# A change to a kernel

A Trainium2 kernel in raw Bass. Each change is traced through the code before it is run; then its result is given, and at the end why.

## The inputs

From the reference program:

~~~python
D_MODEL = 1024
BATCH = 1
SEQ = 1024
DEPTH = 2
DEC_BATCH = 8
DEC_SEQ = 16
PAST_LEN = 256
CHUNK = 64
N_EVEN = (DEPTH + 1) // 2
N_ODD = DEPTH // 2
EPS = 1e-6
F32 = jnp.float32
FOX_HEADS = 8
FOX_HEAD_DIM = 64
FOX_WIDTH = FOX_HEADS * FOX_HEAD_DIM
FOX_QBLOCK = 128
FOX_F_BIAS = 4.0
ML_HEADS = 4
ML_HEAD_DIM = 128
ML_WIDTH = ML_HEADS * ML_HEAD_DIM
ML_CONV = 4
ML_F_BIAS = 3.0
GLA_HEADS = 4
GLA_DK = 128
GLA_DV = 256
GLA_KW = GLA_HEADS * GLA_DK
GLA_VW = GLA_HEADS * GLA_DV
GLA_RANK = 16
GLA_TAU = 16.0
D_FF = 4 * D_MODEL
EVEN_SPLITS = (FOX_WIDTH, FOX_WIDTH, FOX_WIDTH, FOX_HEADS,
               2 * ML_WIDTH, ML_WIDTH, ML_WIDTH, ML_HEADS, ML_HEADS)
EVEN_IN = 3 * FOX_WIDTH + FOX_HEADS + 4 * ML_WIDTH + 2 * ML_HEADS
ODD_SPLITS = (GLA_KW, GLA_KW, GLA_VW, GLA_VW, GLA_RANK)
ODD_IN = 2 * GLA_KW + 2 * GLA_VW + GLA_RANK
kernel_name = "fox_mlstm_gla_streaming_step"
_drawn_inputs = setup_inputs
def setup_inputs(seed: int = 0) -> dict:
    key = jax.random.key(seed)
    ks = iter(jax.random.split(key, 32))
    def nrm(shape, scale=1.0):
        return jax.random.normal(next(ks), shape, F32) * scale
    D = D_MODEL
    return {
        "x_prompt": nrm((BATCH, SEQ, D)),
        "x_sample": nrm((DEC_BATCH, DEC_SEQ, D)),
        "cache_fox_k": nrm((N_EVEN, DEC_BATCH, PAST_LEN, FOX_HEADS, FOX_HEAD_DIM)),
        "cache_fox_v": nrm((N_EVEN, DEC_BATCH, PAST_LEN, FOX_HEADS, FOX_HEAD_DIM)),
        "cache_fox_logf": jax.nn.log_sigmoid(FOX_F_BIAS + nrm((N_EVEN, DEC_BATCH, PAST_LEN, FOX_HEADS))),
        "state_mlstm_c": nrm((N_EVEN, DEC_BATCH, ML_HEADS, ML_HEAD_DIM, ML_HEAD_DIM), 0.5),
        "state_mlstm_n": nrm((N_EVEN, DEC_BATCH, ML_HEADS, ML_HEAD_DIM), 0.5),
        "state_mlstm_m": nrm((N_EVEN, DEC_BATCH, ML_HEADS)),
        "state_mlstm_conv": nrm((N_EVEN, DEC_BATCH, ML_CONV - 1, 2 * ML_WIDTH)),
        "state_gla_s": nrm((N_ODD, DEC_BATCH, GLA_HEADS, GLA_DK, GLA_DV)),
        "norm_mix": 1.0 + nrm((DEPTH, D), 0.05),
        "norm_ffn": 1.0 + nrm((DEPTH, D), 0.05),
        "norm_final": 1.0 + nrm((D,), 0.05),
        "w_in_even": nrm((N_EVEN, D, EVEN_IN), D ** -0.5),
        "b_fox_f": FOX_F_BIAS + nrm((N_EVEN, FOX_HEADS), 0.5),
        "conv_w_ml": nrm((N_EVEN, ML_CONV, 2 * ML_WIDTH), ML_CONV ** -0.5),
        "conv_b_ml": nrm((N_EVEN, 2 * ML_WIDTH), 0.02),
        "b_ml_i": nrm((N_EVEN, ML_HEADS), 0.1),
        "b_ml_f": ML_F_BIAS + nrm((N_EVEN, ML_HEADS), 0.5),
        "g_ml": 1.0 + nrm((N_EVEN, ML_WIDTH), 0.05),
        "w_in_odd": nrm((N_ODD, D, ODD_IN), D ** -0.5),
        "w_gla_a2": nrm((N_ODD, GLA_RANK, GLA_KW), GLA_RANK ** -0.5),
        "b_gla_a": nrm((N_ODD, GLA_KW), 0.02),
        "g_gla": 1.0 + nrm((N_ODD, GLA_VW), 0.05),
        "w_out": nrm((DEPTH, D, D), D ** -0.5),
        "w_ff1": nrm((DEPTH, D, D_FF), D ** -0.5),
        "w_ff2": nrm((DEPTH, D_FF, D), D_FF ** -0.5),
    }
def setup_inputs(seed=0):
    import zlib
    import numpy as np
    out = dict(_drawn_inputs(seed))
    spreads = {}
    factors = {'cache_fox_logf': 2.783, 'b_gla_a': 5.824, 'g_gla': 3.23}
    for name, (base, spread) in spreads.items():
        noise = np.random.default_rng([zlib.crc32(name.encode()), seed]).standard_normal(out[name].shape)
        drawn = base * np.exp(spread * noise) if base else spread * noise
        out[name] = __import__('jax').numpy.asarray(drawn.astype(out[name].dtype))
    for name, factor in factors.items():
        out[name] = (out[name] * factor).astype(out[name].dtype)
    return out
~~~

## The kernel

This version passes the check below. Parts that the changes do not touch are left out, as marked.

~~~python
from contextlib import ExitStack
import numpy as np
import concourse.bass as bass
from concourse import mybir
F32 = mybir.dt.float32
F32R = mybir.dt.float32r
ALU = mybir.AluOpType
ACT = mybir.ActivationFunctionType
AX = mybir.AxisListType
P = 128
D = 1024
KC = D // P
SEQ, NSEQ, STEP, PAST = 1024, 8, 16, 256
T = SEQ + NSEQ * STEP
NT = T // P
PT = SEQ // P
GN = T // 3
FH, FD = 8, 64
MH, MD = 4, 128
GH, GK, GV = 4, 128, 256
TAPS = 4
FF = 4 * D
SLAB = 2048
COLS = 256
EPS = 1e-6
BIG = 1e30
TAU = 16.0
LEVELS = [64, 32, 16, 8, 4, 2, 1]
UNIT = 4672
UPAD = 3 + SEQ + NSEQ * (STEP + 3)
E_FQ, E_FK, E_FV, E_FF, E_MQK, E_MV, E_MO, E_MI, E_MF = 0, 512, 1024, 1536, 1544, 2568, 3080, 3592, 3596
O_GQ, O_GK, O_GV, O_GG, O_GA = 0, 512, 1024, 2048, 3072
C_ID, C_MQ, C_MC, C_MB, C_ONE, C_MW, C_IND, C_C16, C_PAR = 0, 128, 256, 384, 512, 640, 880, 888, 904
C_N = 908
def constants():
    a, b = np.arange(P)[:, None], np.arange(P)[None, :]
    same = (a // STEP) == (b // STEP)
    c = np.zeros((P, C_N), np.float32)
    c[:, C_ID:C_ID + P] = np.eye(P)
    c[:, C_MQ:C_MQ + P] = np.where(b <= a, 0, -BIG)
    c[:, C_MC:C_MC + P] = np.where(a <= b, 0, -BIG)
    c[:, C_MB:C_MB + P] = np.where((a <= b) & same, 0, -BIG)
    c[:, C_ONE:C_ONE + P] = 1
    wide = np.full((P, 240), BIG, np.float32)
    wide[:, 112:128] = np.where(np.arange(STEP)[None, :] <= (np.arange(P) % STEP)[:, None], 0, BIG)
    c[:, C_MW:C_MW + 240] = wide
    c[:, C_IND:C_IND + 8] = (a // STEP) == np.arange(NSEQ)[None, :]
# ... lines 48 to 55 stand in the diff
    gmask[:, 7] = np.eye(P)
    later = np.zeros((P, 3, 384), np.float32)
    strict = (b < a).astype(np.float32)
    later[:, 0, 0:128] = strict
    later[:, 1, 0:128] = 1
    later[:, 1, 128:256] = strict
    later[:, 2, 0:256] = 1
    later[:, 2, 256:384] = strict * same
    return {"c_masks": c, "c_sel": sel.reshape(P, 1024), "c_levels": gmask.reshape(P, 1024),
            "c_later": later.reshape(P, 1152)}
def link(eng, sem, count, instruction):
    count[0] += 1
    instruction.then_inc(sem, 1)
    eng.wait_ge(sem, count[0])
def streaming_step(nc, i, o, scratch, park_mo, park_mv, park_gv, park_cb):
    ctx = ExitStack()
    with ctx:
        def sb(name, shape):
            return ctx.enter_context(nc.sbuf_tensor(name, shape, F32))
        def sem(name):
            return ctx.enter_context(nc.semaphore(name))
        at_units = -(-nc.sbuf_base // 32) * 32
        pairs = [sb(f"units{2 * q}", [P, 2 * UNIT]) for q in range(4)]
        pairs_r = [nc.alloc_sbuf_tensor_at(f"units{2 * q}_r", [P, 2 * UNIT], F32R, offset=at_units + q * 8 * UNIT)
                   for q in range(4)]
        def span(start, end, of=pairs):
            q = start // (2 * UNIT)
            assert end <= (q + 1) * 2 * UNIT
            return of[q][:, start - q * 2 * UNIT:end - q * 2 * UNIT]
        raw = sb("raw", [P, 2, SLAB])
        at_split = -(-nc.sbuf_base // 32) * 32
# ... lines 87 to 93 stand in the diff
        at_glrow = -(-nc.sbuf_base // 32) * 32
        glrow = sb("glrow", [P, T])
        glrow_r = nc.alloc_sbuf_tensor_at("glrow_r", [P, T], F32R, offset=at_glrow)
        small = sb("small", [P, 992])
        at_junk = -(-nc.sbuf_base // 32) * 32
        junk256 = sb("junk256", [P, GV])[:, :]
        junk256_r = nc.alloc_sbuf_tensor_at("junk256_r", [P, GV], F32R, offset=at_junk)
        FKST = sb("key_rows", [P, 512])[:, :]
        ps = ctx.enter_context(nc.psum_tensor("ps", [P, 8, 512], F32))
        used = [0]
        def few(n):
            used[0] += n
            assert used[0] <= 992
            return small[:, used[0] - n:used[0]]
        def unit(k, n=4608, at=0):
            return span(k * UNIT + at, k * UNIT + at + n)
        def fm(k, chunks=4):
            return unit(k, chunks * T).rearrange("p (c t) -> p c t", c=chunks)
        def tm(k, width):
            return unit(k, NT * width).rearrange("p (n w) -> p n w", n=NT)
        def mask(c, n=P):
            return masks[:, c:c + n]
        ident = mask(C_ID)
        convstate = few(KC * 27).rearrange("p (c n) -> p c n", c=KC)
        history = few(KC * 24).rearrange("p (c n) -> p c n", c=KC)
        params = few(56)
        gbias = few(3)
# ... lines 121 to 127 left out
        dve_own, act_own, pool_own = sem("dve_own"), sem("act_own"), sem("pool_own")
        raw_in = [sem("raw_in0"), sem("raw_in1")]
        hi_ready, lo_ready, slab_begun = sem("hi_ready"), sem("lo_ready"), sem("slab_begun")
        const_in, param_in, gate_in, odd_in = (
            sem(n) for n in ("const_in", "param_in", "gate_in", "odd_in"))
# ... lines 133 to 148 left out
        s_kt, s_kta, s_ktd, s_q, s_r, s_rows, s_s, s_mx, s_p, s_pt, s_pts, s_o, s_oev, s_ot, s_ott = (
            sem("s_" + n) for n in ("kt", "kta", "ktd", "q", "r", "rows", "s", "mx", "p", "pt", "pts", "o", "oev", "ot", "ott"))
# ... lines 151 to 153 left out
        m_rows, m_sk, m_dm, m_w, m_g, m_q, m_a, m_kw, m_o, m_num, m_sq, m_u, m_cn = (
            sem("m_" + n) for n in ("rows", "sk", "dm", "w", "g", "q", "a", "kw", "o", "num", "sq", "u", "cn"))
# ... lines 156 to 171 left out
        def columns(w, at):
            return w[:, at:at + COLS].rearrange("(k p) n -> p k n", p=P)
        def slabs_of(w, at, n):
            return [columns(w, at + COLS * c) for c in range(n)]
# ... lines 176 to 200 left out
        def hi_of(act, n, free=False):
# ... lines 202 to 204 left out
            act.activation(split[:, n % 2, 0, :], raw[:, n % 2, :], ACT.Copy).then_inc(hi_ready, 1)
        def lo_of(pool, n):
            pool.wait_ge(hi_ready, slabs_done(n, HI))
            pool.tensor_tensor(split[:, n % 2, 1, :], raw[:, n % 2, :], split[:, n % 2, 0, :], ALU.subtract).then_inc(lo_ready, 1)
# ... lines 209 to 211 left out
        def weights(n, part, k, c0, width, chunk=COLS):
            return split[:, n % 2, part, :].rearrange("p (k n) -> p k n", n=chunk)[:, k, c0:c0 + width]
# ... lines 214 to 228 left out
        def part(k):
            return span(k * UNIT, k * UNIT + NT * D, pairs_r).rearrange("p (c t) -> p c t", c=KC)
        def hidden(k):
            return span(k * UNIT, k * UNIT + 4 * T, pairs_r).rearrange("p (c t) -> p c t", c=4)
# ... lines 233 to 245 left out
        def norm_parts(k):
            if k == 0:
                return unit(6, 2048).rearrange("p (b d) -> p b d", b=2), unit(6, 1024, 2048), unit(6, 1024, 3072)
            return spare[:, :].rearrange("p (b d) -> p b d", b=2), glrow[:, 0:1024], sel.rearrange("p h t -> p (h t)")
# ... lines 250 to 257 left out
        def root_mean_square(act, own, junk, row, n):
            link(act, act_own, own, act.activation(junk, row, ACT.Square, scale=D ** -0.5, accum_out=ssum[:, n:n + 1]))
            act.activation(ssum[:, n:n + 1], ssum[:, n:n + 1], ACT.Sqrt, bias=eps).then_inc(sq_done, 1)
        def norm_act(act, own, between):
# ... lines 262 to 270 left out
            for n in range(NT):
                act.wait_ge(tr_ready, n + 1)
                act.activation(part(hi)[:, :, n * P:(n + 1) * P], two_banks(n), ACT.Copy).then_inc(norm_hi, 1)
# ... lines 274 to 285 left out
        def norm_dve(dve):
            hi, lo = norms[0][1:3]
            def low(n):
                t = slice(n * P, (n + 1) * P)
                dve.wait_ge(norm_hi, n + 1)
                dve.tensor_tensor(part(lo)[:, :, t], two_banks(n), part(hi)[:, :, t], ALU.subtract).then_inc(tr_taken, 1)
# ... lines 292 to 305 left out
        def tile_high(act, k, n):
            act.wait_ge(tr_ready, NT * k + n + 1)
            act.activation(part(norms[k][1])[:, :, n * P:(n + 1) * P], turn_banks(n), ACT.Copy).then_inc(norm_hi, 1)
        def tile_low(dve, k, n):
            t = slice(n * P, (n + 1) * P)
            dve.wait_ge(norm_hi, NT * k + n + 1)
            dve.tensor_tensor(part(norms[k][2])[:, :, t], turn_banks(n), part(norms[k][1])[:, :, t],
                              ALU.subtract).then_inc(tr_taken, 1)
# ... lines 314 to 380 left out
        def out_columns(layer, job):
            n, kind = OUT_JOBS[job]
            odd = (OUT0, OUT1)[layer] % 2
            at, width = {0: (COLS * odd, COLS), 1: (0, 2 * COLS), 2: (COLS * (1 - odd), COLS), 3: (2 * COLS, 2 * COLS)}[kind]
            return n, at, width
        def out_slots(layer):
            at = (6, 2)[layer] * UNIT
            return span(at, at + 4 * SLAB, pairs_r).rearrange("p (r a n) -> p r a n", r=2, a=2)
        def out_act(act, layer, sources, own):
            base = (OUT0, OUT1)[layer]
            for n in range(NT):
                t = slice(n * P, (n + 1) * P)
                if n == PT and not layer:
                    act.wait_ge(h_mix, NT)
                for c, src in enumerate(sources):
                    last = act.activation(part(0)[:, 4 * c:4 * c + 4, t], src[:, :, t], ACT.Copy)
# ... lines 397 to 405 left out
        def out_pool(pool, layer, between):
# ... lines 407 to 410 left out
            for m in (base + 2, base + 3):
                pool.wait_ge(hi_ready, slabs_done(m, HI))
                slot = out_slots(layer)[:, m % 2]
                pool.tensor_tensor(slot[:, 1], raw[:, m % 2, :], slot[:, 0], ALU.subtract).then_inc(lo_ready, 1)
            lo_of(pool, base + 4)
        def out_pe(pe, layer, between):
            h = part(0), part(4)
            base = (OUT0, OUT1)[layer]
            right = (split[:, :, :, :], out_slots(layer))
            def job(j):
                n, at, width = out_columns(layer, j)
# ... lines 422 to 429 left out
                regions = {0: base % 2, 1: slice(0, 2), 2: 1 - base % 2, 3: slice(0, 2)}[kind]
# ... lines 431 to 449 left out
        def out_dve(dve, layer, x, sources, between):
            def add(j):
# ... lines 452 to 454 left out
                n, at, width = out_columns(layer, j)
                xx = x[:, n, at:at + width]
                dve.tensor_tensor(xx, xx, ps[:, j % 4, 0:width], ALU.add).then_inc(w_add, 1)
            for n in range(NT):
                t = slice(n * P, (n + 1) * P)
                dve.wait_ge(mix_hi, NT * layer + n + 1)
                for c, src in enumerate(sources):
                    last = dve.tensor_tensor(part(4)[:, 4 * c:4 * c + 4, t], src[:, :, t],
                                             part(0)[:, 4 * c:4 * c + 4, t], ALU.subtract)
# ... lines 464 to 476 left out
        HTMP_ = (spare[:, 0:T], glrow[:, :])
# ... lines 478 to 484 left out
        def plain_hidden(layer):
            at = (6, 2)[layer] * UNIT
            return span(at, at + 4 * T).rearrange("p (c t) -> p c t", c=4)
        def left_slots(layer):
            at = (6, 2)[layer] * UNIT + 4 * T
            rows = (spare_r[:, :], span(at, at + 2048, pairs_r), span(at + 2048, at + 4096, pairs_r))
            return [row.rearrange("p (a k t) -> p a k t", a=2, k=2) for row in rows]
        def left_third(layer):
            at = (6, 2)[layer] * UNIT + 4 * T + 3072
            return span(at, at + 1024).rearrange("p (k t) -> p k t", k=2)
        left_ninth = glrow_r[:, 0:1024].rearrange("p (a k t) -> p a k t", a=2, k=4)
        def quarter(hidden_, r, c):
            return hidden_[:, 2 * c:2 * c + 2, 512 * r:512 * r + 512]
        def right_slot(base, s, part):
            return split[:, (base + s // 2) % 2, part, 1024 * (s % 2):1024 * (s % 2) + 1024]
        def right_raw(base, r, c):
            return raw[:, (base + c) % 2, 1024 * r:1024 * r + 1024]
        right_sum = sel.rearrange("p h t -> p (h t)")
        def mlp_pe(pe, layer, base, h, hid):
# ... lines 504 to 577 left out
            def last_block():
# ... lines 579 to 581 left out
                def pieces(j, bank, chunks):
                    half, n = j // NT, j % NT
                    for k in chunks:
                        for q, (a, b) in enumerate(PASSES):
                            one = pe.matmul(ps[:, bank, :], hid[b][:, k, n * P:(n + 1) * P],
                                            weights(base + 2 + half, a, k, 0, 512, 512),
# ... lines 588 to 615 left out
        def mlp_act(act, layer, base, hid, own):
# ... lines 617 to 621 left out
            def summed_block(blk):
# ... lines 623 to 640 left out
                act.activation(split[:, (base + 1) % 2, 0, :], raw[:, (base + 1) % 2, :], ACT.Copy).then_inc(hi_ready, 1)
# ... lines 642 to 648 left out
                left_high(left_ninth[:, 0, 0:2], plain[:, 0:2, SEQ:T])
# ... lines 650 to 658 left out
                left_high(left_ninth[:, 0, 2:4], plain[:, 2:4, SEQ:T])
# ... lines 660 to 681 left out
                act.activation(split[:, base % 2, 0, :], raw[:, base % 2, :], ACT.Copy).then_inc(hi_ready, 1)
# ... lines 683 to 711 left out
        def mlp_pool(pool, layer, base, gain):
            highs, splits = slabs_done(base, HI), slabs_done(base, LO)
            squares, lows = counted(layer, 8, HC), counted(layer, 9, HC)
            def summed_block(blk):
# ... lines 716 to 719 left out
                def slab_low(r):
                    pool.tensor_tensor(split[:, r, 1, :], raw[:, r, :], split[:, r, 0, :], ALU.subtract).then_inc(lo_ready, 1)
                def right_low(slot, src):
                    pool.tensor_tensor(right_slot(base, slot, 1), src, right_slot(base, slot, 0), ALU.subtract).then_inc(lo_ready, 1)
                def minus(out, x, y):
                    pool.tensor_tensor(out, x, y, ALU.subtract).then_inc(lo_ready, 1)
# ... lines 726 to 764 left out
        def mlp_dve(dve, layer, x, hid):
# ... lines 766 to 768 left out
            def summed_block(blk):
# ... lines 770 to 774 left out
                def low(count, slot, src, high):
                    dve.wait_ge(ff_hi, blk * 9 + (highs + count))
                    dve.tensor_tensor(slot, src, high, ALU.subtract).then_inc(ff_lo, 1)
                def add(count, n, half, bank):
                    dve.wait_ge(ff_y, blk * READS + (sums + count))
                    xx = x[:, n, half * 512:(half + 1) * 512]
# ... lines 781 to 786 left out
                dve.tensor_tensor(s3, p11, p21, ALU.subtract).then_inc(ff_sq, 1)
                low(1, a0[:, 1], p11, a0[:, 0])
                low(2, left_ninth[:, 1, 0:2], plain[:, 0:2, SEQ:T], left_ninth[:, 0, 0:2])
# ... lines 790 to 792 left out
                low(4, left_ninth[:, 1, 2:4], plain[:, 2:4, SEQ:T], left_ninth[:, 0, 2:4])
# ... lines 794 to 800 left out
                dve.tensor_tensor(p11, p21, p11, ALU.subtract).then_inc(ff_sq, 1)
# ... lines 802 to 805 left out
                dve.tensor_tensor(p12, p12, p11, ALU.subtract).then_inc(ff_sq, 1)
# ... lines 807 to 818 left out
                for at, n in enumerate(SUMS_LAST):
                    add(28 + at, n, 1, X_BANK[n])
            def last_block():
                blk = LASTB
                highs_, sums_ = highs + 9 * LASTB, sums + READS * LASTB
                for j in range(HC):
# ... lines 825 to 828 left out
                    dve.tensor_tensor(hid[1][:, j], tmp, hid[0][:, j], ALU.subtract).then_inc(ff_lo, 1)
                def add(j, bank):
                    half, n = j // NT, j % NT
                    dve.wait_ge(ff_y, sums_ + j + 1)
                    xx = x[:, n, half * 512:(half + 1) * 512]
                    dve.tensor_tensor(xx, xx, ps[:, bank, :], ALU.add).then_inc(ff_add, 1)
                def rest(n):
                    add(NT + n, n % 4)
                for j in range(NT):
                    add(j, YBANK[j % 8])
                if layer:
                    final_tiles(rest)
                else:
                    norm_tiles_dve(dve, 2, rest)
            def final_tiles(add):
                for n in range(NT + 1):
                    if n < NT:
                        add(n)
                    if n == 0:
                        dve.wait_ge(gain_in, 16 * 5)
                        continue
                    m = n - 1
                    inverse(dve, NT * 4 + m)
                    dve.wait_ge(root_ready, NT * 4 + m + 1)
                    if m >= 4:
                        dve.wait_ge(slot_moved[m % 4], 16 * (m // 4))
                    dve.scalar_tensor_tensor(out=unit(0, D, (m % 4) * D), in0=x[:, m], scalar=rstd[:, m:m + 1],
                                             in1=norm_parts(4)[2], op0=ALU.mult, op1=ALU.mult).then_inc(y_ready, 1)
            with dve.Fori(0, LASTB) as blk:
                summed_block(blk)
            last_block()
        base2 = 2 * UNIT
        F_LOG, F_TMP, F_SUM = spare[32:40, 0:T], glrow[32:40, :], sel.rearrange("p h t -> p (h t)")[32:40, :]
        M_LOG, M_TMP = spare[0:4, 0:T], glrow[0:4, :]
# ... lines 863 to 868 stand in the diff
        ibT = few(NT * MH).rearrange("p (n h) -> p n h", n=NT)
        ecl = few(2 * 32).rearrange("p (r h b) -> p r h b", r=2, h=GH)
        osum = few(8)
        SSQ, DEN, HSC = (few(NT * MH).rearrange("p (n h) -> p n h", n=NT) for _ in range(3))
        FNROW = sel.rearrange("p h t -> p (h t)")
        KP = [[span(UNIT + 1024 * (2 * r + q), UNIT + 1024 * (2 * r + q + 1), pairs_r) for q in range(2)] for r in range(2)]
        split_row = split.rearrange("p a b n -> p (a b n)")
        QP = [[split_row[:, 3 * T + 1024 * (2 * r + q):3 * T + 1024 * (2 * r + q + 1)] for q in range(2)] for r in range(2)]
        ident_r, mask_r = junk256_r[:, 0:P], junk256_r[:, P:2 * P]
        def head_rows(h):
            r = 64 * (h % 2)
            return slice(r, r + 64), slice(64 - r, 128 - r), slice(64 - r, 65 - r), slice(96 - r, 97 - r)
        def inverse_of(j):
            return stat[:, 12 + j % 4:13 + j % 4]
        PR = [span(base2 + 6144 + 1024 * r, base2 + 7168 + 1024 * r) for r in range(2)]
        PR += [span(base2 + 2048 + 1024 * r, base2 + 3072 + 1024 * r) for r in range(2)]
        PTS = [spare[:, 1024 * r:1024 * (r + 1)] for r in range(2)] + [span(base2 + 1024 * r, base2 + 1024 * (r + 1)) for r in range(2)]
        fox_jobs = [(h, q) for h in range(FH) for q in range(PT)]
        NJ = len(fox_jobs)
        def act_copies(j):
            long = [i for i, (_, q) in enumerate(fox_jobs[:j]) if q >= 4]
            return len(long) + max(0, (long[-1] - 3) // 2)
        def act_inverses(p):
            return p + 1 + sum(q >= 4 for _, q in fox_jobs[:2 * p + 5])
        place = [base2]
        def take(n):
            place[0] += n
            return span(place[0] - n, place[0])
        place[0] = base2 + 4096
        SEQ_IN = [take(2048), lend[:, T:T + 2048], raw[:, 0], raw[:, 1]]
# ... lines 899 to 905 left out
        SEQ_IN += [lend[:, 3 * T + 2048 * r:3 * T + 2048 * r + 2048] for r in range(2)]
# ... lines 907 to 916 left out
        HST = take_heads(2) * (PT // 2) + [glrow[:, 0:512].rearrange("p (h t) -> p h t", h=MH)]
# ... lines 918 to 924 left out
        QGB = [lend[:, T:T + NSEQ * 144], unit(4, NSEQ * 144, 1024)]
# ... lines 926 to 929 left out
        HJUNK = lend[:, 3328:3840].rearrange("p (h d) -> p h d", h=MH)
        EL = [lend[:, 3584 * r:3584 * (r + 1)].rearrange("p (l h t) -> p l h t", l=7, h=GH)
# ... lines 932 to 939 left out
        KST = glrow[:, 512:1024].rearrange("p (h t) -> p h t", h=GH)
# ... lines 941 to 945 left out
        LEVEL_MASK = sel.bitcast(mybir.dt.uint32)
# ... lines 947 to 971 left out
        def sample(row):
            return row[:, SEQ:T].rearrange("p (b t) -> p b t", b=NSEQ)
        def starts(n):
            return slice(SEQ, T, STEP) if n else slice(0, SEQ, P)
        GATE_ST = (glrow[:, :], spare[:, 0:T])
        PIECE_ST = [spare[:, T + COLS * r:T + COLS * (r + 1)] for r in range(3)]
# ... lines 978 to 984 left out
        def _(sp):
            def place_of(n, chunk):
                return raw[:, n % 2, :].rearrange("p (k n) -> p k n", n=chunk)
            def load(n, src):
                if n >= 2:
                    sp.wait_ge(lo_ready, slabs_done(n - 2, LO))
                if isinstance(src, tuple):
                    for at, width, column in src:
                        w = we if n == GATES0 else wo_
                        sp.dma_start(place_of(n, COLS)[:, :, at:at + width],
# ... lines 995 to 1010 left out
            def attention_loads():
# ... lines 1012 to 1014 left out
                rows = o["p_fox_v"][0, 0].rearrange("(n p) h d -> p n (h d)", p=P)
                sp.dma_start(FV[:, 0:2], rows[:, 0:2]).then_inc(fv_in[0], 16)
                sp.dma_start(FV[:, 2:PT], rows[:, 2:PT]).then_inc(fv_in[1], 16)
# ... lines 1018 to 1058 left out
            for n, src in enumerate(odd_slabs):
                load(ODD + n, src)
                if ODD + n == OUT1 + 1:
                    for stage in (pe_stage, act_stage, dve_stage, pool_stage):
                        sp.wait_ge(stage, S_GLA)
                    for g, (c0, c1) in enumerate(((0, P), (P, 3 * P), (3 * P, T))):
# ... lines 1065 to 1080 left out
                    for g in range(3):
                        at = slice(3 * g * D, (3 * g + 3) * D)
# ... lines 1083 to 1087 left out
                        sp.dma_start(wide(6)[:, at], scratch[:, at]).then_inc(x_in[g], 16)
            mlp(1, MLP1)
        @block.gpsimd
        def _(pool):
            outs, pown = [0], [0]
# ... lines 1093 to 1099 left out
            pool.dma_start(gbias[32:40, 0:1], i["b_fox_f"].rearrange("o h -> h o")).then_inc(gate_in, 16)
            pool.dma_start(gbias[0:4, 1:2], i["b_ml_i"].rearrange("o h -> h o")).then_inc(gate_in, 16)
            pool.dma_start(gbias[0:4, 2:3], i["b_ml_f"].rearrange("o h -> h o")).then_inc(gate_in, 16)
            with nc.allow_non_contiguous_dma(reason="32 values"):
                pool.dma_start(mbefore[0:4, 1:9], i["state_mlstm_m"][0].rearrange("b h -> h b")).then_inc(gate_in, 16)
# ... lines 1105 to 1138 left out
            with nc.allow_non_contiguous_dma(reason="36 values"):
                put(o["p_mlstm_m"][0].rearrange("o h -> h o"), MM[:, SEQ - 1:SEQ])
                put(o["s_mlstm_m"][0].rearrange("b h -> h b"), MM[:, SEQ + STEP - 1:T:STEP])
# ... lines 1142 to 1146 left out
            def query_parts(h):
                r, o = head_rows(h)[:2]
                pool.wait_ge(f_kh, 2 * h + 6)
                link(pool, pool_own, pown, pool.tensor_copy(QP[h % 2][0][r], QP[h % 2][1][r]))
                return pool.tensor_tensor(QP[h % 2][0][o], FQ[r, h // 2, 0:SEQ], QP[h % 2][1][r], ALU.subtract)
            def first_queries(half):
                r, o = head_rows(0)[:2]
                t = slice(512 * half, 512 * half + 512)
                gate_columns(0, t)
                pool.wait_ge(f_kh, 3 * half + 2)
                link(pool, pool_own, pown, pool.tensor_tensor(QP[0][0][o, t], FQ[r, 0, t], QP[0][1][r, t], ALU.subtract))
            def key_parts(h):
                r, o, row, row2 = head_rows(h)
                pool.wait_ge(f_kh, 2 * h + 5)
                link(pool, pool_own, pown, pool.tensor_copy(KP[h % 2][0][o], KP[h % 2][0][r]))
                link(pool, pool_own, pown, pool.tensor_tensor(KP[h % 2][1][r], FK[r, h // 2, 0:SEQ], KP[h % 2][0][r], ALU.subtract))
            def key_sums(h):
                row, row2 = head_rows(h)[2:]
                pool.wait_ge(f_nh, h + 2)
                return pool.tensor_tensor(KP[h % 2][1][row2], FNROW[row], KP[h % 2][1][row], ALU.subtract)
            def gate_columns(h, t):
                _, o, row, row2 = head_rows(h)
                two = QP[h % 2][1][:, t].bitcast(F32)
                link(pool, pool_own, pown, pool.memset(two[o], 0.0))
                link(pool, pool_own, pown, pool.memset(two[row], 1.0))
                link(pool, pool_own, pown, pool.memset(two[row2], 1.0))
            enter(pool, S_FOX)
            for half in range(2):
                first_queries(half)
                pool.drain().then_inc(f_qz, 1)
            gate_columns(1, slice(0, SEQ))
            put(o["p_fox_logf"][0, 0].rearrange("(n p) h -> p n h", p=P), lfT[:, 0:PT])
            put(o["s_fox_logf"][0].rearrange("b t h -> (b t) h"), lfT[:, PT])
            pool.wait_ge(f_pts, 2)
            sums_row(2)
            for h in range(1, FH):
                key_parts(h)
                link(pool, pool_own, pown, query_parts(h))
                key_sums(h).then_inc(f_qz, 1)
                if h + 2 < FH:
                    pool.wait_ge(f_qz, h + 2)
                    sums_row(h + 2)
            leave(pool, pool_stage)
            enter(pool, S_FOXS)
            pool.memset(QB, 0.0).then_inc(zeroed, 1)
            pool.wait_ge(s_kt, 5)
            pool.dma_start(sel.rearrange("p h t -> p (h t)"), i["c_sel"]).then_inc(gate_in, 16)
            all_pieces_out(4 * NT)
            pool.memset(MV[:, :, :, 128:129], 1.0)
# ... lines 1196 to 1201 stand in the diff
            pool.memset(CN.rearrange("p h d -> p (h d)"), 0.0).then_inc(m_cn, 1)
            def gated_queries(n):
                pool.wait_ge(m_g, n + 1)
                if n >= 2:
                    pool.wait_ge(m_o, n - 1)
                pool.tensor_tensor(QG[n % 2], MQ[:, :, n * P:(n + 1) * P], GB[n % 2], ALU.mult).then_inc(m_q, 1)
            def heads_scaled(n):
                pool.wait_ge(h_root, n + 1)
                if n >= 2:
                    pool.wait_ge(h_tr, n - 1)
                pool.tensor_tensor(HST[n], NUM[n % 2][:, :, 0:128], HSC[:, n].unsqueeze(2).broadcast_to([P, MH, MD]),
                                   ALU.mult).then_inc(h_hs, 1)
            gated_queries(0)
            for n in range(PT):
                gated_queries(n + 1)
                if n == 0:
                    pool.memset(QGB[0], 0.0).then_inc(zeroed, 1)
                if n >= 1:
                    heads_scaled(n - 1)
            heads_scaled(PT - 1)
            leave(pool, pool_stage)
            enter(pool, S_MLS)
            pool.memset(QGB[1], 0.0).then_inc(zeroed, 1)
            put(o["p_mlstm_c"][0, 0].rearrange("h e d -> e h d"), CN_OUT)
            put(o["p_mlstm_n"][0, 0], NOUT[0:4, :])
            pool.wait_ge(c_o, 1)
            put(o["p_mlstm_conv"][0, 0], CONV_ROWS[0:3, :])
            put(o["s_mlstm_conv"][0].rearrange("b j f -> (b j) f"), CONV_ROWS[3:27, :])
# ... lines 1230 to 1250 left out
            pool.dma_start(sel.rearrange("p h t -> p (h t)"), i["c_levels"]).then_inc(odd_in, 16)
            pool.dma_start(WA2[0:16, :], i["w_gla_a2"][0]).then_inc(odd_in, 16)
            link(pool, pool_own, pown, pool.memset(RESET, 1.0))
# ... lines 1254 to 1266 left out
            def differences(n, levels):
                cb = CB[:, :, n * P:(n + 1) * P]
                pool.wait_ge(cb_back[0 if n < 1 else 1 if n < 3 else 2], 16)
                for l in levels:
# ... lines 1271 to 1278 left out
                    pool.tensor_tensor(first, edge, c_first, ALU.subtract)
                    pool.tensor_tensor(second, c_second, edge, ALU.subtract).then_inc(l_d, 1)
            def key_differences(n):
# ... lines 1282 to 1286 left out
                pool.tensor_tensor(KS2[n % 2].rearrange("p h (b t) -> p h b t", t=seg),
                                   ends[:, :, :, seg - 1:seg].broadcast_to([P, GH, P // seg, seg]), ends,
                                   ALU.subtract).then_inc(l_kd, 1)
            def state_factors(n):
                t = slice(n * P, (n + 1) * P)
# ... lines 1292 to 1333 left out
        def _(pe):
# ... lines 1335 to 1345 left out
            h = part(0), part(2)
# ... lines 1347 to 1367 left out
            def rows_turn():
                pe.wait_ge(g_rows, 1)
                for n in range(NT):
                    t = slice(n * P, (n + 1) * P)
# ... lines 1372 to 1374 left out
                    last = pe.transpose(ps[:, 0, 108 + n * 4:112 + n * 4], MM[:, t], ident[0:4, 0:4])
# ... lines 1376 to 1453 left out
            def seq_keys(b):
# ... lines 1455 to 1458 left out
                for j in range(2):
                    for c in range(4):
                        at = c * 256 + j * P
                        last = pe.transpose(ps[:, at // 512, at % 512:at % 512 + P], KIN[b][:, j, c * P:(c + 1) * P], ident)
# ... lines 1463 to 1502 left out
            def seq_turn(b):
                pe.wait_ge(s_oev, b + 1)
                if b >= 1:
                    pe.wait_ge(s_ott, b)
                pe.transpose(ps[:, 6, 0:P], HEADS[b % 2], ident).then_inc(s_ot, 1)
            seq_keys(0)
            gate_rows()
            seq_scores(0)
            seq_keys(1)
            for b in range(NSEQ):
                if b + 1 < NSEQ:
                    seq_scores(b + 1)
                seq_probs(b)
                if b + 2 < NSEQ:
                    seq_keys(b + 2)
                if b >= 1:
                    seq_turn(b - 1)
                seq_values(b)
            seq_turn(NSEQ - 1)
            leave(pe, pe_stage)
            enter(pe, S_ML)
            pe.wait_ge(gate_in, 80)
            pe.wait_ge(park_moves, 16 * NT)
            def ml_inputs(n):
                t = slice(n * P, (n + 1) * P)
                if n >= 1:
                    pe.wait_ge(m_dm, n)
# ... lines 1530 to 1541 stand in the diff
                for h in range(MH):
                    last = pe.matmul(ps[:, 2, h * P:(h + 1) * P], MK[:, h, t], MQ[:, h, t], start=True, stop=True)
                last.then_inc(m_sk, 1)
                if n >= 1:
                    pe.wait_ge(m_kw, n)
                for h in range(MH):
                    last = pe.transpose(ps[:, 3, h * P:(h + 1) * P], MK[:, h, t], ident)
                last.then_inc(m_sk, 1)
            def heads_turn(n, bank):
                pe.wait_ge(h_hs, n + 1)
                for h in range(MH):
                    last = pe.transpose(ps[:, bank, h * P:(h + 1) * P], HST[n][:, h], ident)
                last.then_inc(h_tr, 1)
            ml_inputs(0)
            for n in range(PT):
                ml_inputs(n + 1)
                if n >= 2:
                    pe.wait_ge(m_dm, n + 2)
                    heads_turn(n - 2, 0)
                pe.wait_ge(m_a, n + 1)
                pe.wait_ge(m_q, n + 1)
                pe.wait_ge(m_cn, n + 1)
                if n >= 1:
                    pe.wait_ge(m_num, n)
                for h in range(MH):
                    out = ps[:, 4 + h // 2, (h % 2) * 129:(h % 2 + 1) * 129]
                    pe.matmul(out, AT[n % 2][:, h], MV[:, n, h], start=True, stop=False)
                    last = pe.matmul(out, QG[n % 2][:, h], CN[:, h], start=False, stop=True)
# ... lines 1570 to 1631 left out
            mlp_pe(pe, 0, MLP0, (part(0), part(4)), HID0)
            leave(pe, pe_stage)
            enter(pe, S_PROJ1)
            h = part(0), part(4)
# ... lines 1636 to 1675 left out
            def gla_level(n, l):
                t = slice(n * P, (n + 1) * P)
# ... lines 1678 to 1719 left out
            def gla_seq_update(h):
                for b in range(NSEQ):
                    if h >= 1 and b % 2 == 0:
                        pe.wait_ge(l_sn, 1 + 4 * PT + NSEQ * (h - 1) + b + 2)
                    rows = slice(32 * (b // 2), 32 * (b // 2) + 32)
                    last = pe.matmul(state_bank(b), KEB[b % 2][rows, h], GVT[rows, PT, h * GV:(h + 1) * GV],
# ... lines 1726 to 1762 left out
            mlp_pe(pe, 1, MLP1, (part(0), part(4)), HID1)
        @block.scalar
        def _(act):
            own = [0]
            rows = unit(0, P)
            for r, src in ((0, i["conv_w_ml"][0].rearrange("j (c p) -> (j c) p", p=P)),
# ... lines 1769 to 1772 left out
                act.dma_start(rows[r:r + src.shape[0], :], src).then_inc(param_in, 16)
# ... lines 1774 to 1783 left out
            def silu(j):
                act.wait_ge(conv_done, j + 1)
                one = act.activation(conv_out(j), conv_out(j), ACT.Silu)
                if j >= 4:
                    link(act, act_own, own, one)
                    act.activation(conv_out(j), conv_out(j), ACT.Copy, scale=MD ** -0.5)
            act.wait_ge(zeroed, Z_CONV)
            for j in range(20):
# ... lines 1792 to 1795 left out
                if j < KC:
# ... lines 1797 to 1802 left out
                    link(act, act_own, own, act.activation(
# ... lines 1804 to 1825 left out
            act.wait_ge(gate_in, 64)
# ... lines 1827 to 1829 left out
            act.activation(as_groups(M_LOG), ps[64:68, 0:3, 0:GN], ACT.Identity, bias=gbias[0:4, 2:3])
# ... lines 1831 to 1835 left out
            for j in range(4 * NT):
# ... lines 1837 to 1842 left out
                if j == 1:
                    act.wait_ge(g_a, 1)
                    link(act, act_own, own, act.activation(M_TMP, M_TMP, ACT.Exp))
                    act.activation(M_TMP, M_TMP, ACT.Ln, bias=1.0).then_inc(g_b, 1)
                if j == 3:
                    act.wait_ge(g_a, 2)
                    link(act, act_own, own, act.activation(F_TMP, F_TMP, ACT.Exp))
# ... lines 1850 to 1873 left out
            def first_head(half):
                r, _, row, _ = head_rows(0)
                t = slice(512 * half, 512 * half + 512)
                act.activation(KP[0][0][r, t], FK[r, 0, t], ACT.Copy).then_inc(f_kh, 1)
                act.activation(QP[0][1][r, t], FQ[r, 0, t], ACT.Copy).then_inc(f_kh, 1)
                if half == 0:
# ... lines 1880 to 1910 left out
            for h in range(1, FH):
                at = (0, 1, 2) if h == 1 else (PT * h - 10, PT * h - 8, PT * h - 6)
                high_at.update(zip(at, ((high_keys, h), (high_queries, h), (high_sums, h))))
# ... lines 1914 to 1977 left out
            def ml_root(n):
                act.wait_ge(h_mean, n + 1)
                link(act, act_own, own, act.activation(HSC[:, n], SSQ[:, n], ACT.Ln))
# ... lines 1981 to 2038 left out
            for m in range(4):
# ... lines 2040 to 2045 left out
                link(act, act_own, own, act.activation(CTMP[:, m], CTMP[:, m], ACT.Exp))
# ... lines 2047 to 2054 left out
            for c in range(8):
# ... lines 2056 to 2059 left out
                link(act, act_own, own, act.activation(as_groups(GG[:, c]), group(j), ACT.Silu))
# ... lines 2061 to 2084 left out
            def gla_norm(n):
# ... lines 2086 to 2091 left out
                link(act, act_own, own, last)
                link(act, act_own, own, act.activation(osum[:, 4:8], osum[:, 0:4], ACT.Ln, bias=eps))
                link(act, act_own, own, act.activation(osum[:, 4:8], osum[:, 4:8], ACT.Exp, scale=-0.5))
# ... lines 2095 to 2126 left out
        def _(dve):
            own = [0]
            def after(ins):
                link(dve, dve_own, own, ins)
# ... lines 2131 to 2135 left out
            def conv(j):
                dve.wait_ge(fm_taken, j + 1)
                u, v = conv_in(j), conv_out(j)
                for tap in range(1, TAPS):
# ... lines 2140 to 2144 left out
                    if tap < TAPS - 1:
                        after(second)
# ... lines 2147 to 2157 left out
            runs = [(slice(0, SEQ), mbefore[0:4, 0:1])]
            runs += [(slice(SEQ + b * STEP, SEQ + (b + 1) * STEP), mbefore[0:4, 1 + b:2 + b]) for b in range(NSEQ)]
            def i_run(b):
                return I_SAMPLE[:, (b - 1) * STEP:b * STEP] if b else I_PROMPT
            dve.wait_ge(g_raw, 1)
            dve.scalar_tensor_tensor(out=M_TMP, in0=M_LOG, scalar=-1.0, in1=M_LOG, op0=ALU.mult, op1=ALU.min).then_inc(g_a, 1)
            dve.scalar_tensor_tensor(out=F_TMP, in0=F_LOG, scalar=-1.0, in1=F_LOG, op0=ALU.mult, op1=ALU.min).then_inc(g_a, 1)
            dve.wait_ge(gate_in, 64)
            dve.wait_ge(g_b, 1)
            after(dve.scalar_tensor_tensor(out=M_LOG, in0=M_LOG, scalar=0.0, in1=M_TMP, op0=ALU.min, op1=ALU.subtract))
            B_ = M_TMP
            for t in [slice(n * P, (n + 1) * P) for n in range(PT)] + [t for t, _ in runs[1:]]:
                last = dve.tensor_tensor_scan(B_[:, t], M_LOG[:, t], M_LOG[:, t], 0.0, ALU.add, ALU.min)
            after(last)
            dve.wait_ge(g_raw, 2)
            for b, (t, m0) in enumerate(runs):
                last = dve.tensor_tensor_scan(MM[:, t], M_LOG[:, t], i_run(b), m0, ALU.add, ALU.max)
            after(last)
            dve.tensor_tensor(I_PROMPT, I_PROMPT, B_[:, 0:SEQ], ALU.subtract)
            after(dve.tensor_tensor(I_SAMPLE, I_SAMPLE, B_[:, SEQ:T], ALU.subtract))
            dve.tensor_tensor(BM, B_, MM, ALU.subtract)
            dve.wait_ge(g_b, 2)
            after(dve.scalar_tensor_tensor(out=F_LOG, in0=F_LOG, scalar=0.0, in1=F_TMP, op0=ALU.min, op1=ALU.subtract))
            dve.tensor_tensor_scan(F_SUM, F_LOG[:, 0:SEQ], F_LOG[:, 0:SEQ], 0.0, ALU.add, ALU.min).then_inc(g_rows, 1)
            leave(dve, dve_stage)
            enter(dve, S_FOX)
            r, other, row, row2 = head_rows(0)
            for half in range(2):
                t = slice(512 * half, 512 * half + 512)
                dve.wait_ge(f_kh, 3 * half + 1)
                dve.tensor_copy(KP[0][0][other, t], KP[0][0][r, t])
                dve.tensor_tensor(KP[0][1][r, t], FK[r, 0, t], KP[0][0][r, t], ALU.subtract)
                dve.wait_ge(f_nh, half + 1)
                dve.tensor_tensor(KP[0][1][row2, t], FNROW[row, t], KP[0][1][row, t], ALU.subtract).then_inc(f_pts, 1)
            after(dve.memset(GL_ALL, 0.0))
            def state_rows():
                dve.tensor_copy(GL[:, 0:P], BM[:, 0:P])
                dve.tensor_tensor(GL[:, P:SEQ].rearrange("p (n t) -> p n t", t=P), BM[:, P:SEQ].rearrange("p (n t) -> p n t", t=P),
                                  MM[:, P - 1:SEQ - 1:P].unsqueeze(2).broadcast_to([4, PT - 1, P]), ALU.add)
                return dve.tensor_tensor(sample(GL), sample(BM), mbefore[0:4, 1:9].unsqueeze(2).broadcast_to([4, NSEQ, STEP]), ALU.add)
            def least(j):
                h, q = fox_jobs[j]
                dve.wait_ge(f_s, j + 1)
                src = ps[:, 2 * (j % 2):2 * (j % 2) + 2, :].rearrange("p b k -> p (b k)")[:, 0:(q + 1) * P]
                dve.tensor_reduce(stat[:, 4 + j % 4:5 + j % 4], src, AX.X, ALU.min).then_inc(f_mx, 1)
            def probs_out(j):
                h, q = fox_jobs[j]
                w = min(q + 1, 4) * P
                dve.wait_ge(f_p, j + 1)
                if j >= 4:
                    dve.wait_ge(f_o, j // 2 - 1)
                dve.reciprocal(inverse_of(j), stat[:, 8 + j % 4:9 + j % 4])
                dve.wait_ge(f_pt, j + 1)
                dve.tensor_copy(PTS[j % 4][:, 0:w], ps[:, 4, 0:w]).then_inc(f_pts, 1)
            def output(p):
                h, q = fox_jobs[2 * p]
                dve.wait_ge(f_aev, act_inverses(p))
                for s in range(2):
                    rows = slice(64 * s, 64 * s + 64)
                    last = dve.tensor_tensor(FQ[head_rows(h)[0], h // 2, (q + s) * P:(q + s + 1) * P], ps[rows, 6 + p % 2, 0:P],
                                             HEADS[p % 2][rows], ALU.mult)
                last.then_inc(f_oev, 1)
            dve.wait_ge(fk_out, 16 * NT)
            dve.wait_ge(out_done, 16 * 2)
            least(0)
            after(state_rows())
# ... lines 2224 to 2247 left out
            def seq_out(b):
                dve.wait_ge(s_p, b + 1)
                after(dve.reciprocal(stat[:, 6 + b % 2:7 + b % 2], stat[:, 4 + b % 2:5 + b % 2]))
# ... lines 2251 to 2254 left out
            def seq_features(b):
                dve.wait_ge(s_ot, b + 1)
                t = slice(SEQ + b * STEP, SEQ + (b + 1) * STEP)
# ... lines 2258 to 2264 left out
            for r in range(2):
                dve.tensor_copy(KT2[:, r, :, 256:384], FK[:, :, SEQ:T])
            dve.tensor_copy(EACH[0:64].rearrange("p (x t) -> p x t", t=STEP), ident[0:64, 0:64].unsqueeze(2).broadcast_to([64, 64, STEP]))
            dve.wait_ge(zeroed, Z_QB)
            for r in range(2):
                last = dve.tensor_copy(QB[64 * r:64 * r + 64, :, :, 16 * r:16 * r + 16],
                                       FQ[64 * r:64 * r + 64, :, SEQ:T].rearrange("p c (b t) -> p c b t", b=NSEQ))
# ... lines 2272 to 2312 left out
            def ml_mean(n):
                dve.wait_ge(m_num, n + 1 if n < PT else PT + MH)
                den, d = NUM[n % 2][:, :, 128:129], DEN[:, n].unsqueeze(2)
                after(dve.scalar_tensor_tensor(out=d, in0=den, scalar=-1.0, in1=den, op0=ALU.mult, op1=ALU.max))
                after(dve.scalar_tensor_tensor(out=DEN[:, n], in0=enmT[:, n], scalar=1e18, in1=DEN[:, n], op0=ALU.min, op1=ALU.max))
                after(dve.scalar_tensor_tensor(out=DEN[:, n], in0=DEN[:, n], scalar=EPS, in1=DEN[:, n], op0=ALU.mult, op1=ALU.mult))
# ... lines 2319 to 2340 left out
            after(ml_state(PT - 1))
# ... lines 2342 to 2371 left out
            after(dve.tensor_tensor(gates, GB[PT % 2][0:NSEQ, :, STEP - 1:P:STEP],
                                    ident[0:NSEQ, 0:NSEQ].unsqueeze(1).broadcast_to([NSEQ, MH, NSEQ]), ALU.mult))
            after(dve.tensor_reduce(NGATE[0:NSEQ, 32:36], gates, AX.X, ALU.add))
            dve.wait_ge(c_ct, 3)
            dve.wait_ge(c_in, 16 * MH + 32)
            for h in range(MH):
                d = slice(h * P, (h + 1) * P)
# ... lines 2379 to 2397 left out
            for m in range(4):
# ... lines 2399 to 2402 left out
                after(dve.scalar_tensor_tensor(out=CTMP[:, m], in0=CB_[:, m], scalar=0.0, in1=CTMP[:, m], op0=ALU.min,
                                               op1=ALU.subtract))
                after(dve.tensor_scalar(CTMP[:, m], CTMP[:, m], 1.0 / TAU, None, ALU.mult))
# ... lines 2406 to 2409 left out
            def gla_factors(n):
                t = slice(n * P, (n + 1) * P)
# ... lines 2412 to 2435 left out
            after(dve.memset(LA, 0.0))
# ... lines 2437 to 2448 left out
            after(dve.memset(LA, 0.0))
# ... lines 2450 to 2495 left out
def kernel(**inputs):
# ... lines 2497 to 2508 left out
    park_mo = nc.dram_tensor("park_mo", (P, 4, T), F32, kind="Internal").ap()
    park_mv = nc.dram_tensor("park_mv", (T, MH * MD), F32, kind="Internal").ap()
    park_gv = nc.dram_tensor("park_gv", (T, GH * GV), F32, kind="Internal").ap()
    park_cb = nc.dram_tensor("park_cb", (P, 4, T), F32, kind="Internal").ap()
# ... lines 2513 to 2515 left out
~~~

## The check

Each version is built for the chip and then run in the instruction-level simulator with its race detector on. The run must end, and the outputs must be finite and agree with the reference within bounds. A version can fail by a data race, a semaphore race, a deadlock, NaN or inf, wrong values, a read of memory that it has not written, or a refusal by the build. The simulator fills memory that was never written with NaN and refuses most reads of bytes that still belong to an earlier tile.

## Change 1, to the kernel above

~~~diff
--- before.py
+++ after.py
@@ -48,8 +48,9 @@
     c[:, C_PAR:C_PAR + 2] = (a // STEP) % 2 == np.arange(2)[None, :]
     c[:, C_C16:C_C16 + 16] = (a % STEP) <= np.arange(STEP)[None, :]
     sel = np.zeros((P, 8, P), np.float32)
-    for h in range(8):
-        sel[h, h, :] = 1
+    for h in range(4):
+        for part in range(3):
+            sel[32 * part + h, h, :] = 1
     gmask = np.zeros((P, 8, P), np.float32)
     for i, w in enumerate(LEVELS):
         gmask[:, i] = (a // (2 * w) == b // (2 * w)) & (a % (2 * w) < w) & (b % (2 * w) >= w)
@@ -87,7 +88,9 @@
         lend = sb("lend", [P, 4 * SLAB])
         split = nc.alloc_sbuf_tensor_at("split", [P, 2, 2, SLAB], F32R, offset=at_split)
         masks = sb("masks", [P, C_N])
+        at_sel = -(-nc.sbuf_base // 32) * 32
         sel = sb("sel", [P, 8, P])
+        sel_r = nc.alloc_sbuf_tensor_at("sel_r", [P, 8, P], F32R, offset=at_sel)
         at_spare = -(-nc.sbuf_base // 32) * 32
         spare = sb("spare", [P, 2048])
         spare_r = nc.alloc_sbuf_tensor_at("spare_r", [P, 2048], F32R, offset=at_spare)
@@ -863,6 +866,9 @@
         I_PROMPT, I_SAMPLE = sel.rearrange("p h t -> p (h t)")[0:4, :], spare[0:4, 1920:2048]
         BM_ALL, GL_ALL = glrow[:, :], lend[:, 0:T]
         MM, BM, GL = M_LOG, BM_ALL[0:4], GL_ALL[0:4]
+        BM_PARTS, GL_PARTS = glrow_r[:, :], split.rearrange("p a b n -> p (a b n)")[:, 0:T]
+        SPREAD = sel_r[:, 4:8]
+        ROUNDED = split.rearrange("p a b n -> p (a b n)")[0:4, 4 * SLAB - T // 2:4 * SLAB]
         RESET = glrow[:, :]
         mbefore = few(9)
         enmT = few(NT * MH).rearrange("p (n h) -> p n h", n=NT)
@@ -1196,6 +1202,17 @@
             for n in range(NT):
                 pool.dma_start(MV[:, n, :, 0:128],
                                park_mv[n * P:(n + 1) * P].rearrange("p (h d) -> p h d", h=MH)).then_inc(park_moves, 16)
+            for rows, parts in ((GL, GL_PARTS), (BM, BM_PARTS)):
+                for half in range(2):
+                    t = slice(half * T // 2, (half + 1) * T // 2)
+                    link(pool, pool_own, pown, pool.tensor_copy(ROUNDED, rows[:, t]))
+                    pool.tensor_copy(parts[64:68, t], ROUNDED)
+                    link(pool, pool_own, pown, pool.tensor_tensor(rows[:, t], rows[:, t], ROUNDED, ALU.subtract))
+                    link(pool, pool_own, pown, pool.tensor_copy(ROUNDED, rows[:, t]))
+                    pool.tensor_copy(parts[32:36, t], ROUNDED)
+                    link(pool, pool_own, pown, pool.tensor_tensor(parts[0:4, t], rows[:, t], ROUNDED, ALU.subtract))
+            pool.wait_ge(gate_in, 80)
+            pool.tensor_copy(SPREAD, sel[:, 0:4])
             leave(pool, pool_stage)
             enter(pool, S_ML)
             pool.dma_start(fm(6), park_mo).then_inc(park_moves, 16)
@@ -1530,12 +1547,12 @@
                 if n >= 4:
                     pe.wait_ge(h_mix, n - 3)
                 for h in range(MH):
-                    last = pe.matmul(ps[:, 0, h * P:(h + 1) * P], sel[:, h, :], BM_ALL[:, t], start=True, stop=True)
+                    last = pe.matmul(ps[:, 0, h * P:(h + 1) * P], SPREAD[:, h], BM_PARTS[:, t], start=True, stop=True)
                 last.then_inc(m_rows, 1)
                 if n >= 1:
                     pe.wait_ge(m_g, n)
                 for h in range(MH):
-                    last = pe.matmul(ps[:, 1, h * P:(h + 1) * P], sel[:, h, :], GL_ALL[:, t], start=True, stop=True)
+                    last = pe.matmul(ps[:, 1, h * P:(h + 1) * P], SPREAD[:, h], GL_PARTS[:, t], start=True, stop=True)
                 last.then_inc(m_rows, 1)
                 if n >= 1:
                     pe.wait_ge(m_a, n)
~~~

### Trace

1. The hunks, in order.
   - `c_sel`: the one-hot rows change from `sel[h,h]` for 8 heads to `sel[32*part+h, h]` for 4 heads and 3 parts.
   - `sel_r`: an F32R alias of `sel` at `at_sel`.
   - Names: `BM_PARTS` (`glrow_r`), `GL_PARTS` (`split` columns 0:1152), `SPREAD` (`sel_r[:, 4:8]`), `ROUNDED` (`split` rows 0:4, columns 7616:8192).
   - Pool at the end of S_FOXS: splits GL and BM into three F32R parts, waits `gate_in` 80, then copies `sel[:, 0:4]` to `SPREAD`.
   - PE in `ml_inputs`: the eight row-spreading matmuls into banks 0 and 1 use the F32R operands.

2. Alias addresses. `at_sel` is computed immediately before `sel` is allocated, by the same expression used for `at_spare` and `at_glrow`. `sel_r` has the same [P, 8, P] shape and 4-byte elements, so it takes no new space. `SPREAD` is elements 512:1024 of `sel`. Its source, `sel[:, 0:4]`, is elements 0:512. They are disjoint.

3. Does `GL_PARTS` alias GL itself? `lend` is allocated after `at_split`, and `split` sits at `at_split`. So `split` columns 0:1152 are the bytes of `GL_ALL = lend[:, 0:T]`, and `BM_PARTS` likewise shares bytes with `BM_ALL`. The split is therefore in place and must be run by hand.
   - GL, half 0, t = 0:576. `ROUNDED` = hi(GL), linked.
   - `parts[64:68, t]` = hi, unlinked.
   - GL = GL − hi, linked. `ROUNDED` = hi(residual), linked.
   - `parts[32:36, t]` = mid, unlinked.
   - `parts[0:4, t]` = residual − mid, linked, written over GL with the same pattern.
   Half 1 takes 576:1152. The widths are 576 everywhere, equal to `ROUNDED`. The result is low, mid and high on rows 0:4, 32:36 and 64:68.

4. Is the overwrite of `ROUNDED` safe after the unlinked copy to rows 64:68? The Trainium skill, in the GPSIMD reference, warns that consecutive Pool instructions are not a barrier between cores, and that a semaphore completion requires all eight cores. Here the copy reads ROUNDED, the next instruction (linked) only reads ROUNDED too, and the rewrite comes after the wait on that link. Each core begins an instruction only after its share of the one before. So when all cores have signalled the linked subtraction, each has finished the copy. The copy's own input was fenced by the link in front of it. The second unlinked copy, to rows 32:36, is followed by the linked write of `parts[0:4]`, and the next half's ROUNDED write comes after that. This closes for all four trips.

5. Operand legality. Pool touches only SBUF. The starts are 0, 32 and 64 with 4 partitions each, and the two tensor inputs both start at 0. Pool already moves F32R rows across partitions (`pool.tensor_copy(KP[h % 2][0][o], KP[h % 2][0][r])`) and writes F32R from an F32 minus F32R subtraction. An F32 to F32R `tensor_copy` on Pool is the new form. Its output dtype is F32R, as with the ACT copies that form the high parts.

6. Is `ROUNDED` free during S_FOXS? The printed users of lend in that stage are GL (0:1152), `SEQ_IN` (1152:3200) and `lend[:, 3*T + 2048*r ...]`, which is 3456:5504 and 5504:7552. `QP` ends at 3456+4096 = 7552 as well and belongs to S_FOX. 7616 lies above all of these. Lines 899 to 905 are left out, so no further user can be named; nothing printed collides.

7. Are the sources written, and by whom? BM comes from `dve.tensor_tensor(BM, B_, MM, ...)` in the gate stage. GL comes from `state_rows()` under `after` in S_FOX. Pool reads both past `enter(pool, S_FOXS)`. The body of `enter` is left out, but the passing flow already reads `lfT` and other engines' results past such a boundary.

8. Remaining rows under K = 128. GL rows outside the three groups hold zero from `dve.memset(GL_ALL, 0.0)` over all partitions. Rows 32:40 of `glrow` held `F_TMP`; 32:36 are overwritten with mid, and 36:40 are finite and meet zero selector rows. Rows 64:68 are overwritten. The remaining `glrow` rows were already read through `BM_ALL[:, t]` over all partitions against zero weights, so they are written and finite. NaN does not arise.

9. Does the F32R operand need rounded producers everywhere? Rows filled by an F32 memset feed F32R matmuls already: `gate_columns` memsets `QP[...].bitcast(F32)`. The values are zeros here. `SPREAD` is written under F32R, and 0 and 1 are exact.

10. `sel` ordering. `gate_in` receives 16 for each of the three biases and `mbefore`, making 64, and 16 for the `c_sel` load, making 80. At 80 every one of the five DMAs is complete, since no later increment is printed. The skill's DMA page says only the full count proves data landed, and `wait_ge(gate_in, 80)` is that full count. The DMA was issued by this same queue earlier in the stage, so the wait cannot deadlock. The `SPREAD` copy is unlinked; does `leave` cover it? PE crosses `enter(pe, S_ML)` before reading. The body of `leave` is not printed, but the other stages end in bare instructions too.

11. Is anything else using the old `c_sel`? PE's only printed wait for 80 is in S_ML, and the printed selectors there are heads 0 to 3. A matmul over rows 0:4 would read the same one-hot. Whether an unprinted line uses BM or GL after the split cannot be decided; `MM`, which feeds `rows_turn` and the outputs, is untouched.

12. Values. Before, one fp32 product with 1; now low + mid + high, accumulated in fp32. Each part subtracts the rounded one exactly, so the sum restores the value to about fp32 precision. Large gate sums keep their low bits. Had only one part been kept, exp would see the error; three parts remove that.

13. PE trips. n = 0, 1 and 8 read t = 0:128, 128:256 and 1024:1152, all within 1152. `SPREAD[:, h]` is [128, 128] for h = 0..3, and each output is 128 columns of bank 0 or 1. All of PE's semaphores keep their counts. Each matmul is its own start and stop group in disjoint columns, so later has_written clears lose nothing.

14. Weighing. No fault is met first. The riskiest new access is the in-place reuse of `ROUNDED` between unlinked cross-partition copies; it is closed by the `link` on the following `pool.tensor_tensor(..., ROUNDED, ALU.subtract)`. The residual risk is the unseen use of lend above 7616 and of `sel`. The forecast is that the version passes.

Verdict before the run: it passes the check (chance of passing: 82 in 100).

### Result

The version read memory that it had not written, or went out of bounds.

~~~text
RuntimeError: Attempt to read data for sbuf tensor glrow_r_56 (id: 23) accessed memory that's potentially conflicting with
  - glrow (line 75, 
~~~

## Trying a fix

The message, cut after "line 75,", refuses a read through `glrow_r` of bytes that still belong to `glrow`. `pe.matmul(..., SPREAD[:, h], BM_PARTS[:, t], ...)` reads 128 partitions, but the change writes `BM_PARTS` only on 0:4, 32:36 and 64:68, which is 12 of them. The other 116 were last written as `glrow`; zero selector weights do not prevent their being read. The next matmul repeats the slip: the remaining rows of `GL_PARTS` were written through `lend` and are read through `split`. A repair has to make every contracted row a `glrow_r` or `split` row. Splitting blocks of 32 rows fills 0:96 without touching `BM` before it is split, as a whole-alias memset would; the contraction can then stop at 96, where the nonzero selector rows have already ended.

~~~diff
--- before.py
+++ after.py
@@ -869,5 +869,5 @@
         BM_PARTS, GL_PARTS = glrow_r[:, :], split.rearrange("p a b n -> p (a b n)")[:, 0:T]
         SPREAD = sel_r[:, 4:8]
-        ROUNDED = split.rearrange("p a b n -> p (a b n)")[0:4, 4 * SLAB - T // 2:4 * SLAB]
+        ROUNDED = split.rearrange("p a b n -> p (a b n)")[0:32, 4 * SLAB - T // 2:4 * SLAB]
         RESET = glrow[:, :]
         mbefore = few(9)
@@ -1203,13 +1203,13 @@
                 pool.dma_start(MV[:, n, :, 0:128],
                                park_mv[n * P:(n + 1) * P].rearrange("p (h d) -> p h d", h=MH)).then_inc(park_moves, 16)
-            for rows, parts in ((GL, GL_PARTS), (BM, BM_PARTS)):
+            for rows, parts in ((GL_ALL[0:32], GL_PARTS), (BM_ALL[0:32], BM_PARTS)):
                 for half in range(2):
                     t = slice(half * T // 2, (half + 1) * T // 2)
                     link(pool, pool_own, pown, pool.tensor_copy(ROUNDED, rows[:, t]))
-                    pool.tensor_copy(parts[64:68, t], ROUNDED)
+                    pool.tensor_copy(parts[64:96, t], ROUNDED)
                     link(pool, pool_own, pown, pool.tensor_tensor(rows[:, t], rows[:, t], ROUNDED, ALU.subtract))
                     link(pool, pool_own, pown, pool.tensor_copy(ROUNDED, rows[:, t]))
-                    pool.tensor_copy(parts[32:36, t], ROUNDED)
-                    link(pool, pool_own, pown, pool.tensor_tensor(parts[0:4, t], rows[:, t], ROUNDED, ALU.subtract))
+                    pool.tensor_copy(parts[32:64, t], ROUNDED)
+                    link(pool, pool_own, pown, pool.tensor_tensor(parts[0:32, t], rows[:, t], ROUNDED, ALU.subtract))
             pool.wait_ge(gate_in, 80)
             pool.tensor_copy(SPREAD, sel[:, 0:4])
@@ -1548,10 +1548,10 @@
                     pe.wait_ge(h_mix, n - 3)
                 for h in range(MH):
-                    last = pe.matmul(ps[:, 0, h * P:(h + 1) * P], SPREAD[:, h], BM_PARTS[:, t], start=True, stop=True)
+                    last = pe.matmul(ps[:, 0, h * P:(h + 1) * P], SPREAD[0:96, h], BM_PARTS[0:96, t], start=True, stop=True)
                 last.then_inc(m_rows, 1)
                 if n >= 1:
                     pe.wait_ge(m_g, n)
                 for h in range(MH):
-                    last = pe.matmul(ps[:, 1, h * P:(h + 1) * P], SPREAD[:, h], GL_PARTS[:, t], start=True, stop=True)
+                    last = pe.matmul(ps[:, 1, h * P:(h + 1) * P], SPREAD[0:96, h], GL_PARTS[0:96, t], start=True, stop=True)
                 last.then_inc(m_rows, 1)
                 if n >= 1:
~~~

Three blocks of 32 rows by two halves of 576 columns cover exactly what both matmuls now read, all through the F32R names. The added rows were readable and finite in the passing kernel and meet zero selector rows. Links, counts and space stay the same. The risk is a left-out line that uses the wider rows of `glrow`, or `lend` above 7616, during the stage, or still reads `BM` or `GL` through the old name afterwards. A pass is likelier than not. Chance of passing: 77 in 100.

The patched version passed the check.

The pass bears out the ownership fault that the message reports for `glrow_r`. The message does not name `split`: the same slip in `GL_PARTS` is read from the code, and both operands were mended in one run, so the pass does not show that the second would have failed alone. The patched version was not run on a chip. It cures the fault: every contracted row is written under the name that reads it. The three-part split stays, and the contraction shrinks from 128 rows to 96. The try's "last written as `glrow`" rests, for most of the 116 rows, on left-out lines.

## Why change 1 failed

The check's message supplies the deciding rule: most reads under one tensor name, this matmul's among them, are refused where the bytes still belong to another, overlapping one. Before the change, each moving operand was read under the name that had written it.

On a chip the stale rows would be finite: the passing kernel already multiplied all of `BM_ALL` by zero selector rows. The fault is thus the checker's, and the repair satisfies it by real writes.

The trace in hindsight. Step 8 is where the fault was missed: "The remaining `glrow` rows were already read through `BM_ALL[:, t]` over all partitions against zero weights, so they are written and finite." It settled the values but never asked under which name the rows were written.

Step 9 drew a parallel that holds for the dtype but not for the owner of the bytes. `QP[h % 2][1][:, t].bitcast(F32)` is a view of `split` and keeps that owner, whereas the memset of `GL_ALL` goes through the separate tensor `lend`. Step 3 worked out that `split` and `lend` share bytes, yet used it only for the order of the split. Step 2 checked the addresses of `sel_r`, which is not the alias that failed: `SPREAD` is written on all 128 partitions under the name that reads it. Step 14 then ranked the reuse of `ROUNDED` as the riskiest access and passed over the alias read; the patched version keeps that reuse and passes. Step 10's remark that the other stages "end in bare instructions too" is not borne out by the printed stage ends, whose last instructions carry a `then_inc`; it did not decide the result, since the patched version keeps the unlinked copy to `SPREAD` and passes.

To carry over. When an operand is switched to an alias tensor over the same bytes, list the partitions and columns that the instruction reads and check that each was last written under the alias's own name or through a view of it, such as a bitcast. Zero weights and finite old bytes do not satisfy this checker.
